# A change to a kernel

A Trainium2 kernel in Tile. Each change is traced through the code before it is run; then its result is given, and at the end why.

## The inputs

From the reference program:

~~~python
D_MODEL = 1024
BATCH = 1
SEQ = 256
DEPTH = 2
DEC_BATCH = 8
DEC_SEQ = 8
PAST_LEN = 2048
PAGE_SIZE = 128
N_MIXERS = 2
N_LAYERS_A = (DEPTH + 1) // 2
N_LAYERS_B = DEPTH // 2
EPS = 1e-6
D_A = 2 * D_MODEL
G_A = 8
DG_A = D_A // G_A
CHUNK_A = 128
H_B = 8
DK_B = D_MODEL // 8
DV_B = 2 * D_MODEL // H_B
D_B = H_B * DV_B
QK_B = 2 * H_B * DK_B
PROJ_B = QK_B + 2 * D_B + 2 * H_B
CONV_B = 4
CHUNK_B = 64
F_BIAS_INIT = 3.0
D_FF = 2816
CONV_F = 3
kernel_name = "hybrid_gmlp_mlstm_convffn_step"
_drawn_inputs = setup_inputs
def setup_inputs(seed: int = 0) -> dict:
    key = jax.random.key(seed)
    ks = jax.random.split(key, 32)
    def nrm(k, shape, scale):
        return jax.random.normal(k, shape, jnp.float32) * scale
    return {
        "x_prompt": nrm(ks[0], (BATCH, SEQ, D_MODEL), 1.0),
        "x_sample": nrm(ks[1], (DEC_BATCH, DEC_SEQ, D_MODEL), 1.0),
        "state_mlstm_C": nrm(ks[2], (N_LAYERS_B, DEC_BATCH, H_B, DK_B, DV_B), 0.1),
        "state_mlstm_n": nrm(ks[3], (N_LAYERS_B, DEC_BATCH, H_B, DK_B), 0.5),
        "state_mlstm_m": nrm(ks[4], (N_LAYERS_B, DEC_BATCH, H_B), 1.0),
        "state_mlstm_conv": nrm(ks[5], (N_LAYERS_B, DEC_BATCH, CONV_B - 1, QK_B), 1.0),
        "state_ffn_conv": nrm(ks[6], (DEPTH, DEC_BATCH, CONV_F - 1, D_FF), 1.0),
        "norm_mix_g": 1.0 + nrm(ks[7], (DEPTH, D_MODEL), 0.02),
        "norm_ffn_g": 1.0 + nrm(ks[8], (DEPTH, D_MODEL), 0.02),
        "final_norm_g": 1.0 + nrm(ks[9], (D_MODEL,), 0.02),
        "a_w_in": nrm(ks[10], (N_LAYERS_A, D_MODEL, 2 * D_A), D_MODEL ** -0.5),
        "a_ln_g": 1.0 + nrm(ks[11], (N_LAYERS_A, D_A), 0.02),
        "a_ln_b": nrm(ks[12], (N_LAYERS_A, D_A), 0.02),
        "a_w_s": nrm(ks[13], (N_LAYERS_A, G_A, CHUNK_A, CHUNK_A), CHUNK_A ** -0.5),
        "a_b_s": 1.0 + nrm(ks[14], (N_LAYERS_A, G_A, CHUNK_A), 0.1),
        "a_w_out": nrm(ks[15], (N_LAYERS_A, D_A, D_MODEL), D_A ** -0.5),
        "b_w_in": nrm(ks[16], (N_LAYERS_B, D_MODEL, PROJ_B), D_MODEL ** -0.5),
        "b_conv_w": nrm(ks[17], (N_LAYERS_B, CONV_B, QK_B), CONV_B ** -0.5),
        "b_conv_b": nrm(ks[18], (N_LAYERS_B, QK_B), 0.02),
        "b_bias_i": nrm(ks[19], (N_LAYERS_B, H_B), 0.1),
        "b_bias_f": F_BIAS_INIT + nrm(ks[20], (N_LAYERS_B, H_B), 0.5),
        "b_gn_g": 1.0 + nrm(ks[21], (N_LAYERS_B, D_B), 0.02),
        "b_w_out": nrm(ks[22], (N_LAYERS_B, D_B, D_MODEL), D_B ** -0.5),
        "f_w_up": nrm(ks[23], (DEPTH, D_MODEL, 2 * D_FF), D_MODEL ** -0.5),
        "f_conv_w": nrm(ks[24], (DEPTH, CONV_F, D_FF), CONV_F ** -0.5),
        "f_conv_b": nrm(ks[25], (DEPTH, D_FF), 0.02),
        "f_w_down": nrm(ks[26], (DEPTH, D_FF, D_MODEL), D_FF ** -0.5),
    }
def setup_inputs(seed=0):
    import zlib
    import numpy as np
    out = dict(_drawn_inputs(seed))
    spreads = {}
    factors = {'final_norm_g': 2.845, 'a_ln_g': 2.909, 'a_ln_b': 2.906, 'b_gn_g': 6.943, 'f_conv_b': 3.72}
    for name, (base, spread) in spreads.items():
        noise = np.random.default_rng([zlib.crc32(name.encode()), seed]).standard_normal(out[name].shape)
        drawn = base * np.exp(spread * noise) if base else spread * noise
        out[name] = __import__('jax').numpy.asarray(drawn.astype(out[name].dtype))
    for name, factor in factors.items():
        out[name] = (out[name] * factor).astype(out[name].dtype)
    return out
~~~

## The kernel

This version passes the check below. Parts that the changes do not touch are left out, as marked.

~~~python
from contextlib import ExitStack, contextmanager
import numpy as np
import concourse.bass as bass
import concourse.bacc as bacc
import concourse.tile as tile
from concourse import mybir
from concourse.bass_isa import ReduceOp
from concourse.bass_utils import run_bass_kernel_spmd
F32 = mybir.dt.float32
F32R = mybir.dt.float32r
AF = mybir.ActivationFunctionType
ALU = mybir.AluOpType
MULT, ADD, SUB, MAX = ALU.mult, ALU.add, ALU.subtract, ALU.max
P = 128
EPS = 1e-6
TP = 256
NB, NS = 8, 8
T = TP + NB * NS
D = 1024
KD = D // P
DA = 2048
KA = DA // P
NH = 8
DK = 128
DV = 256
DFF = 2816
KF = DFF // P
CW = DV + 2
HV = 160
TURNED = range(1, NH - 1)
V_MIX, V_FFN, V_FIN, V_GN, V_LG, V_LB, V_CB, V_FB, V_FW, V_CW = 0, 16, 32, 40, 56, 72, 88, 104, 148, 280
NVEC = V_CW + 64
def halves(t):
    return t.rearrange("p (a b) -> p a b", a=2)
def parity(x):
    return x.rearrange("p (b a) -> p a b", a=2)
def weave(t):
    return t.rearrange("p (a b) -> p b a", a=2)
def weave_v(t):
    return t[:, :, :CW // 2].rearrange("p a b -> p b a")
class Net:
    def __init__(self, nc, tc, I, O):
        self.nc, self.tc, self.I, self.O = nc, tc, I, O
    def pin(self, ins):
        self.tc.keep_in_program_order(ins)
    strict = False
    def behind(self, ins, first):
        self.tc.add_manual_dep(ins.ins, first.ins.name, mybir.DependencyInfo(
            mybir.DependencyClass.NoSync, mybir.DependencyReason.DATA), reason="behind")
    def hold(self, ins):
        if self.strict:
            self.pin(ins)
        return ins
    def mm(self, out, lhsT, rhs, start, stop, skip=False):
        self.pin(self.nc.tensor.matmul(out, lhsT, rhs, start=start, stop=stop, skip_group_check=skip))
    def tr(self, out, in_, ident):
        self.pin(self.nc.tensor.transpose(out, in_, ident))
    def mm3(self, out, ah, al, bh, bl, start, stop):
        self.mm(out, ah, bh, start, False)
        self.mm(out, ah, bl, False, False)
        self.mm(out, al, bh, False, stop)
    def weights(self):
        I = self.I
        q = []
        def add(w, b, *groups, k0=0):
            for kn in groups:
                q.append((w, b, k0, kn))
                k0 += kn
        add(I["a_wv"], 0, 4)
# ... lines 70 to 80 left out
        def ffn(l):
            for b in range(2 * KF):
                add(I["f_up"][l], b, 8)
            for b in range(KD):
                add(I["f_dn"][l], b, 8, 7, 7)
# ... lines 86 to 103 left out
    AHEAD, SPLIT_AHEAD = 4, 1
    low_last = False
    EARLY_OUT = {(4, 5): (0, 1), (5, 3): (2,), (5, 5): (3, 4), (6, 3): (5,), (6, 5): (6, 7)}
    def prefetch(self, n, m):
        nc = self.nc
        while len(self.loaded) < min(n, len(self.wq)):
            w, b, k0, kn = self.wq[len(self.loaded)]
            raw = self.wraw.tile([P, 8, P], F32, tag="raw", name="raw")
# ... lines 112 to 119 left out
        while len(self.halved) < min(m, len(self.wq)):
# ... lines 121 to 123 left out
            wh = self.wsp.tile([P, 8, P], F32R, tag="wh", name="wh")
            wl = self.wsp.tile([P, 8, P], F32R, tag="wl", name="wl")
# ... lines 126 to 142 left out
    def behind_split(self):
        with self.tc.issue_after(self.last_split.ins), self.tc.issue_after(self.last_low.ins):
            yield
    def take(self):
        i = self.used
        self.prefetch(i + 1 + self.AHEAD, i + 1 + self.SPLIT_AHEAD)
        self.used += 1
        wl = self.halved[i]
        self.halved[i] = None
        return wl, self.wq[i][3]
    def chunk(self, ps, rhs, first, last, part=None, mid=None):
        if part is None:
            (wh, wl), kn = self.take()
# ... lines 156 to 168 left out
    def block(self, kt, rhs, ps=None, mid=None):
        if ps is None:
            ps = self.psm.tile([P, 512], F32, tag="pm", name="pm")
        done = 0
        while done < kt:
            kn = self.wq[self.used][3]
            self.chunk(ps, lambda k: rhs(done + k), done == 0, done + kn == kt, mid=mid)
            done += kn
        return ps
# ... lines 178 to 201 left out
    def vec(self, c):
        return self.xv[:, c:c + 1] if c < 16 else self.vecs[:, c:c + 1]
    def norm_block(self, m, gcol):
        nc = self.nc
        x, h, l = self.xT[:, m, :], self.xh[:, m, :], self.xl[:, m, :]
        if gcol != V_MIX:
            x, h, l = parity(x), halves(h), halves(l)
        g = self.vec(gcol + m)
        self.hold(nc.scalar.activation(h, x, AF.Copy, scale=g))
        self.hold(nc.vector.scalar_tensor_tensor(l, x, g, h.bitcast(F32), op0=MULT, op1=SUB))
    def square_block(self, m, keep=False):
        nc = self.nc
        x = self.xT[:, m, :]
        if m == 0:
            self.acc = self.tp.tile([P, T], F32, tag="acc", name="acc", bufs=2)
            nc.scalar.activation(self.acc, x, AF.Square)
        else:
            self.sq = self.tp.tile([P, T], F32, tag="sq", name="sq", bufs=2)
            self.sq_made = nc.scalar.activation(self.sq, x, AF.Square)
            if not keep:
                self.acc_made = nc.vector.tensor_tensor(self.acc, self.acc, self.sq, op=ADD)
    def tokens(self, a, t):
        return a[:, (0, P, T - P)[t]:(P, TP, T)[t]]
    def norm_mean(self):
        nc = self.nc
        B = T // 32
        tr = self.tp.tile([P, T], F32, tag="sq", name="trn", bufs=2)
        u = self.tp.tile([P, B], F32, tag="nu", name="nu", bufs=2)
        w = self.tp.tile([64, B], F32, tag="nw", name="nw", bufs=2)
        self.r = self.tp.tile([P, B + 2], F32, tag="nr", name="nr", bufs=2)
# ... lines 232 to 238 left out
    def norm_cols(self, copy):
        r = self.r
        copy(r[:32, T // 32:], r[:32, T // 32 - 2:T // 32])
        self.rc = self.tp.tile([P, 3], F32, tag="rc", name="rc", bufs=2)
        for q in range(4):
            copy(self.rc[32 * q:32 * q + 32], r[:32, q::4])
    def norm_spread(self):
        nc = self.nc
        B = T // 32
        r = self.r[:, :B]
        nc.vector.tensor_copy(r[32:64], r[:32])
        nc.vector.tensor_copy(r[64:], r[:64])
        rb = self.tp.tile([P, T], F32, tag="rb", name="rb", bufs=1)
        self.rb_made = nc.vector.transpose(rb.rearrange("p (j b) -> p j b", b=32), r.unsqueeze(2).to_broadcast([P, B, 32]))
        self.rb = rb
    def x_rhs(self, k):
        return self.xh[:, k, :], self.xl[:, k, :]
    def residual(self, m, ps):
        x = self.xT[:, m, :]
        self.nc.vector.tensor_tensor(x, ps[:, :T], x, op=ADD)
    def residual_norm(self, m, ps, gcol):
        self.residual(m, ps)
        self.norm_block(m, gcol)
        self.square_block(m)
    def split_y(self, yh, yl, y):
        self.split(halves(yh), halves(yl), parity(y))
    def split(self, yh, yl, y):
        self.parts = (self.nc.scalar.copy(yh, y), self.nc.vector.tensor_tensor(yl, y, yh.bitcast(F32), op=SUB))
    def layer_a(self):
        nc, tc, I, O = self.nc, self.tc, self.I, self.O
        with tc.tile_pool(name="ya", bufs=1) as yp, tc.tile_pool(name="la", bufs=1) as lp:
            yh = yp.tile([P, KA, T], F32R, name="yh_a")
            yl = yp.tile([P, KA, T], F32R, name="yl_a")
            v = lp.tile([P, 2, DA], F32, name="v_a")
            vs = lp.tile([P, NH, P], F32, name="v_s")
            st = lp.tile([P, 2, 4, 6], F32, name="st_a")
            sts = lp.tile([P, 8, 6], F32, name="st_s")
            mv = lp.tile([P, 3, 2], F32, name="mv_a")
            ws = lp.tile([P, NH, P], F32, name="ws_a")
            wss = lp.tile([P, NH, P], F32, name="wss_a")
            bs = lp.tile([P, NH, P], F32, name="bs_a")
            rsum = lp.tile([P, NH, P], F32, name="rs_a")
            trit = lp.tile([P, P], F32, name="trit")
            bdt = lp.tile([P, 64], F32, name="bdt")
            xs = lp.tile([P, KD, P], F32R, name="xs_a")
            def x_in(k):
                c = slice(16 + k * T, 16 + k * T + T)
                self.hold(nc.sync.dma_start(self.xv[:, c], I["xv"][:, 2 * P:][:, c]))
            def x_parts(k):
                self.norm_block(k, V_MIX)
                nc.gpsimd.tensor_copy(xs[:, k, :64], self.xh[:, k, TP:T])
                nc.gpsimd.tensor_copy(xs[:, k, 64:], self.xl[:, k, TP:T])
# ... lines 291 to 315 left out
            def group(q, hooks, k=0):
                if q not in vps:
                    pool, tag = (self.psa, "pa") if q % 2 else (self.psm, "pm")
                    vps[q] = [pool.tile([P, 512], F32, tag=tag, name="pv_a") for _ in range(3)]
                self.natural(vps[q], xs, hooks, k)
            folded = {}
            def v_fold(q):
                ps = vps[q]
                tmp = folded[q] = lp.tile([P, 2, P], F32, tag="vs", name="vs_a", bufs=2)
                s4 = ps[2].rearrange("p (a b f) -> p a b f", a=2, b=2)
                for par, r, o in ((0, slice(64, P), slice(0, 64)), (1, slice(0, 64), slice(64, P))):
                    nc.scalar.copy(tmp[r], s4[o, :, par, :])
                    nc.vector.tensor_tensor(tmp[r], s4[r, :, par, :], tmp[r], op=ADD)
            def v_out(q):
                cs = slice(q * 512, (q + 1) * 512)
                if q not in folded:
                    v_fold(q)
                ps, tmp = vps.pop(q), folded.pop(q)
                vq = vs[:, 2 * q:2 * q + 2, :]
                for t, src, vv, out in ((0, ps[0], v[:, 0, cs], st[:, 0, q, :]), (1, ps[1], v[:, 1, cs], st[:, 1, q, :]),
                                        (2, tmp, vq, sts[:, q, :])):
                    nc.scalar.activation(vv, src, AF.Gelu_apprx_tanh, scale=self.rc[:, t:t + 1])
                    nc.vector.bn_stats(out, vv if t < 2 else vv.rearrange("p a f -> p (a f)"))
            def squares():
                with tc.issue_after(self.last_split.ins):
                    for m in range(KD - 4, KD):
                        self.square_block(m)
            def rows_in(k):
                if k + 4 < KD:
                    x_in(k + 4)
                if k + 1 < KD:
                    x_parts(k + 1)
                if k > 3:
                    with tc.issue_after(self.last_split.ins):
                        self.square_block(k - 4)
# ... lines 351 to 360 left out
            def spread():
                with tc.issue_after(low.ins):
                    self.norm_spread()
# ... lines 364 to 367 left out
            ve = lp.tile([P, 3], F32, name="ve_a")
            rs = lp.tile([P, 3], F32, name="rstd_a")
            def v_stats():
                for r, o in ((slice(64, P), slice(0, 64)), (slice(0, 64), slice(64, P))):
                    nc.scalar.copy(sts[r, 4:, :], sts[o, :4, :])
                for t in range(3):
                    nc.vector.bn_aggr(mv[:, t, :], st[:, t] if t < 2 else sts)
                nc.vector.tensor_scalar(ve, mv[:, :, 1], EPS, None, op0=ADD)
                nc.gpsimd.tensor_tensor(rs, ve, self.mhalf.to_broadcast([P, 3]), op=ALU.pow)
                self.ve_made = nc.vector.scalar_tensor_tensor(ve, mv[:, :, 0], -1.0, rs, op0=MULT, op1=MULT)
            def normalise(q):
                for t in range(3):
                    vv = v[:, t, q * 512:(q + 1) * 512] if t < 2 else vs[:, 2 * q:2 * q + 2, :]
                    nc.scalar.activation(vv, vv, AF.Identity, scale=rs[:, t:t + 1], bias=ve[:, t:t + 1])
            gains = []
            def gains_in(q):
                cs = slice(q * 512, (q + 1) * 512)
                gB = lp.tile([P, 512], F32, tag="gB", name="gB", bufs=2)
                bB = lp.tile([P, 512], F32, tag="bB", name="bB", bufs=2)
                for par, r in enumerate((slice(64, P), slice(0, 64))):
                    self.pin(nc.sync.dma_start(gB[r], I["a_ln_g"][par:par + 1, cs].to_broadcast([64, 512])))
                    self.pin(nc.sync.dma_start(bB[r], I["a_ln_b"][par:par + 1, cs].to_broadcast([64, 512])))
                gains.append((gB, bB))
            def v_rows(q):
                cs = slice(q * 512, (q + 1) * 512)
                gB, bB = gains[q]
                halves = (slice(64, P), slice(0, 64))
                with tc.issue_after(self.acc_made.ins):
                    nc.vector.tensor_tensor(gB, gB, vs[:, 4 * q:4 * q + 4, :].rearrange("p a f -> p (a f)"), op=MULT)
                nc.vector.tensor_tensor(bB, bB, gB, op=ADD)
                for par, r in enumerate(halves):
                    nc.sync.dma_start(O["chunk_v"][par, :, cs], bB[r])
            us, ms = {}, {}
            def mix(b):
                g = b // 2
                pm = self.psa.tile([P, 512], F32, tag="pa", name="pmix")
# ... lines 404 to 410 left out
                b2 = lp.tile([P, 1, P], F32, tag="b2", name="b2", bufs=2)
                with tc.issue_after(self.ve_made.ins):
                    nc.vector.scalar_tensor_tensor(b2, rsum[:, g:g + 1, :], self.vec(V_LB + b), bs[:, g:g + 1, :], op0=MULT, op1=ADD)
                y = self.tp.tile([P, T], F32, tag="yf", name="y_a", bufs=2)
# ... lines 415 to 426 left out
            for b in range(16):
# ... lines 428 to 430 left out
                t = lp.tile([P, T], F32, tag="ur", name="ur", bufs=2)
                nc.vector.tensor_tensor(halves(t), parity(ps[:, :T]), halves(self.rb), op=MULT)
                u = lp.tile([P, T], F32, tag="u", name="u", bufs=6)
# ... lines 434 to 453 left out
    def ffn(self, l, gnext):
        nc, tc, I, O = self.nc, self.tc, self.I, self.O
        NPAD = 2 + TP + 10 * NB
        NC = NPAD - 2
        with tc.tile_pool(name=f"yf{l}", bufs=1) as yp, tc.tile_pool(name=f"lf{l}", bufs=1) as lp:
            yh = yp.tile([P, KF, T], F32R, name=f"yh_f{l}")
            yl = yp.tile([P, KF, T], F32R, name=f"yl_f{l}")
            stt = self.fst[l]
            nst = lp.tile([P, KF, 18], F32, name=f"fns{l}")
            pads = []
            for i in range(3):
                pd = lp.tile([P, NPAD], F32, name=f"fpad{l}_{i}")
# ... lines 466 to 468 left out
            def conv(b, ps):
# ... lines 470 to 477 left out
                cv = lp.tile([P, NC], F32, tag="cv", name="fcv", bufs=3)
# ... lines 479 to 482 left out
                gl = lp.tile([P, T], F32, tag="gl", name="fgl", bufs=4)
# ... lines 484 to 487 left out
            def gate(b, ps):
                gl = gls.pop(b)
                y = self.tp.tile([P, T], F32, tag="yf", name="y_f", bufs=2)
                nc.vector.tensor_tensor(y, ps[:, :T], self.rb, op=MULT)
                nc.vector.tensor_tensor(y, y, gl, op=MULT)
                self.split_y(yh[:, b, :], yl[:, b, :], y)
# ... lines 494 to 517 left out
    def final(self, block, lp):
        nc, O = self.nc, self.O
        xg = lp.tile([P, KD, T], F32, name="xg")
        def gain(m, c=slice(0, T)):
            return nc.scalar.activation(xg[:, m, c], self.xT[:, m, c], AF.Copy, scale=self.vec(V_FIN + m))
# ... lines 523 to 527 left out
        ps = block(last)
        x = self.xT[:, last, :]
        sq = self.tp.tile([P, T], F32, tag="sq", name="sq", bufs=2)
        pcs = [self.psa.tile([P, 512], F32, tag="pa", name="pc") for _ in range(3)]
        ms = self.tp.tile([P, 3], F32, tag="ms", name="msf", bufs=2)
        rc = self.tp.tile([P, 3], F32, tag="rc", name="rcf", bufs=2)
        cols = [slice(0, P), slice(P, TP), slice(TP, T)]
        rows = {}
        def turn(t, m0, m1):
            if t not in rows:
                pool, tag = ((self.psm, "pm"), (self.psa, "pa"))[t]
                rows[t] = [pool.tile([P, 512], F32, tag=tag, name="pt") for _ in range(2)]
            for m in range(m0, m1):
                self.tr(rows[t][m // 4][:, m % 4 * P:(m % 4 + 1) * P], xg[:, m, cols[t]], self.ident)
        def power(a, z):
            nc.gpsimd.tensor_tensor(rc[:, a:z], ms[:, a:z], self.mhalf.to_broadcast([P, z - a]), op=ALU.pow)
# ... lines 544 to 558 left out
        y = lp.tile([P, 2, D], F32, name="y_p")
        def out(t, a, z, make):
            b, o = a // 512, a % 512
            self.pin(make(y[:, t, a:z], rows[t][b][:, o:o + z - a], rc[:, t:t + 1]))
            nc.sync.dma_start(O["y"][:, D * t + a:D * t + z], y[:, t, a:z])
# ... lines 564 to 567 left out
        pb = self.psm.tile([P, 512], F32, tag="pm", name="pb")
        self.mm(pb[:, :64], rc[:, 2:3].to_broadcast([P, P]), self.ident[:, 64:], True, True)
        ys = lp.tile([P, KD, 64], F32, name="y_s")
        self.pin(nc.vector.tensor_tensor(ys, xg[:, :, TP:], pb[:, :64].unsqueeze(1).to_broadcast([P, KD, 64]), op=MULT))
        nc.sync.dma_start(O["y"][:, 2 * D:], ys)
    def layer_b(self):
        nc, tc, I, O = self.nc, self.tc, self.I, self.O
        mm, mm3 = self.mm, self.mm3
        NPAD = 3 + TP + 11 * NB
        NC = NPAD - 3
        KSC = DK ** -0.5
        with ExitStack() as ctx:
            lp = ctx.enter_context(tc.tile_pool(name="lb", bufs=1))
            stt, mk = self.bst, self.mk
            nst = lp.tile([P, 16, 27], F32, name="bns")
            gnh = lp.tile([P, 16], F32, name="gnh")
            colsT = lp.tile([P, 3, 96], F32, name="cols")
            X = lp.tile([P, 392], F32R, name="X")
            sel = lp.tile([P, P], F32R, name="sel")
            mo = lp.tile([8, 9], F32, name="mo")
            pads = []
            for i in range(3):
                pd = lp.tile([P, NPAD], F32, name=f"bpad{i}")
                nc.gpsimd.memset(pd[:, 0:3], 0.0)
                pads.append(pd)
            def seg(x):
                return x.rearrange("p (b s) -> p b s", s=NS)
            def pairs(x):
                return x.rearrange("p (j e) -> p j e", e=16)
            def apart(x):
                return x.rearrange("p (j e) -> p j e", e=32)[:, :, :16]
            def sample(x):
                return x[:, TP:NC].rearrange("p (b e) -> p b e", e=11)[:, :, 3:]
            def sample_q(h):
                q = S[h]["q"][0]
                return sample(q) if h < NH - 1 else seg(q[:, TP:T])
            def twice(x):
                return sample(x).unsqueeze(1).to_broadcast([P, 2, NB, NS])
            def gates(rp):
                bif, rst, selr = self.bif, self.rst, self.selr
                RS = rp.tile([P, 384], F32, name="RS")
# ... lines 609 to 611 left out
                def row(name, n=T):
                    return rp.tile([8, n], F32, name=name)
                b, m, aM, g = [row("g" + str(i)) for i in range(4)]
                zi, az = [rp.tile([40, T], F32, name=n) for n in ("zi", "az")]
# ... lines 616 to 619 left out
                pg = self.psa.tile([P, 512], F32, tag="pa", name="pg")
                pz = self.psa.tile([P, 512], F32, tag="pa", name="pz")
                grh, grl = [rp.tile([P, T], F32R, name=n) for n in ("grh", "grl")]
                def shares():
                    for k in range(0, KD, 4):
                        for j in range(4):
                            mm(pg[32 * j:32 * j + 32, :T], self.wg[:, k + j, :], self.xT[:, k + j, :], k == 0, k > 0, skip=True)
                    self.split(grh, grl, pg[:, :T])
                def add_up():
                    for g_ in (grh, grl):
                        mm(pz[:, :T], self.gsum, g_, g_ is grh, g_ is grl)
# ... lines 631 to 666 left out
                ML = M[:, TP + NS - 1::NS]
# ... lines 668 to 695 left out
                pt = self.psm.tile([P, 512], F32, tag="pm", name="pt")
# ... lines 697 to 702 left out
            S = [dict() for _ in range(NH)]
            Y = {}
            def qk_epi(h, j, ps):
# ... lines 706 to 714 left out
                cv = lp.tile([P, NC], F32, tag="cv", name="bcv", bufs=2)
# ... lines 716 to 719 left out
                th = lp.tile([P, NC], F32, tag="th", name="bth", bufs=2)
                s["th"] = nc.scalar.activation(th, cv, AF.Tanh, scale=0.5)
                qs = lp.tile([P, 384], F32, tag="qs", name="qs", bufs=2)
                n = TP if h == NH - 1 else NC
                s["q_"] = nc.vector.scalar_tensor_tensor(qs[:, :n], th[:, :n], 1.0, cv[:, :n], op0=ADD, op1=MULT),
                if n < NC:
                    s["q_"] += nc.vector.scalar_tensor_tensor(seg(qs[:, TP:T]), sample(th), 1.0, sample(cv), op0=ADD, op1=MULT),
                    if j:
                        nc.scalar.copy(qs[:, T:384], qs[:, TP:T])
                        s["ks2"] = qs[:, TP:384]
                nm = "kh" if j else "qh"
                n = P if j else TP
                hh = lp.tile([P, n], F32R, tag=nm, name=nm, bufs=1)
                ll = lp.tile([P, n], F32R, tag=nm + "l", name=nm + "l", bufs=1)
                if j:
                    self.split(hh, ll, qs[:, :n])
                else:
                    self.split_y(hh, ll, qs[:, :n])
                s["hi"] = self.parts[0]
                if j and h < NH - 1:
                    s["ks2"] = lp.tile([P, P], F32, tag="ks2", name="ks2", bufs=2)
                    nc.scalar.copy(s["ks2"].rearrange("p (i b e) -> p i b e", i=2, e=NS), twice(qs))
                    if h in TURNED:
                        turn(h, 0, s["ks2"][:, :64])
                s["qk"[j]] = (qs, hh, ll)
                return self.parts[1]
            def v_epi(h, j, ps):
                vT = lp.tile([P, 384], F32, tag="vT", name="vTb", bufs=2)
                n = TP if h in TURNED else T
                made = nc.scalar.copy(vT[:, :n], ps[:, :n])
                if n == T:
                    made = nc.scalar.copy(vT[:, T:384], ps[:, TP:T])
                if h == 1 and not j:
                    self.behind(S[h]["th"], made)
                if n < T:
                    turn(h, 1 + j, ps[:, TP:T])
                S[h].setdefault("vT", []).append(vT)
            def turn(h, i, x):
                s = S[h]
                if not i:
                    s["kv"] = lp.tile([P, 2, 3, 32], F32, tag="kv", name="kv", bufs=2)
                    s["nat"] = lp.tile([P, 3, P], F32, tag="nat", name="nat", bufs=2)
                s.setdefault("turns", []).append(nc.vector.transpose(s["kv"][:, :, i, :], x))
                a, z = ((0, 1), None, (1, 3))[i] or (0, 0)
                for c in range(2) if z else ():
                    for q in range(0, P, 32):
                        s.setdefault("gathers", []).append(
                            nc.gpsimd.tensor_copy(s["nat"][32 * c:32 * c + 32, a:z, q:q + 32], s["kv"][q:q + 32, c, a:z, :]))
                if not i:
                    nc.gpsimd.tensor_copy(s["nat"][64:, 0, :], s["nat"][:64, 0, :])
            def rows_in(h):
                mb = hp.tile([P, 392], F32, tag="Mb", name="Mb", bufs=3)
                nc.sync.dma_start(mb, I["rows"][h:h + 1, :].to_broadcast([P, 392]))
                S[h]["rows"] = mb
            def scores(h):
# ... lines 775 to 777 left out
                pb = s["rows"] if h else self.psa.tile([P, 512], F32, tag="pa", name="pMb")
                sc = self.psa.tile([P, 512], F32, tag="pa", name="psc")
                mm3(sc[:, :TP], kh, kl, weave(qh), weave(ql), True, True)
                mm(sc[:, TP:384], k[:, P:TP], q[:, P:TP], True, True)
                mm(sc[:, 384:448], s["ks2"], sample_q(h), True, True)
                if not h:
                    mm(pb[:, :392], sel, X, True, True)
                w = hp.tile([P, 448], F32, tag="w", name="w", bufs=1)
# ... lines 786 to 798 left out
                if not h:
                    dec = hp.tile([P, NB], F32, name="dec")
# ... lines 801 to 803 left out
                Pf = hp.tile([P, 448], F32, tag="Pf", name="Pf", bufs=1)
                Ph = hp.tile([P, 384], F32R, tag="Ph", name="Ph", bufs=1)
                Pl = hp.tile([P, 384], F32R, tag="Pl", name="Pl", bufs=1)
# ... lines 807 to 811 left out
                both = Ps.rearrange("p i (j e) -> p i j e", e=32)[:, :, :, :16]
                s["Ps"] = nc.scalar.copy(both[64:], both[:64]), self.parts[1]
                s["P"] = (Ph, Pl, dec)
            def v_nat(h):
                s = S[h]
                n = 2 if h in TURNED else 3
                pv = [self.psa.tile([P, 512], F32, tag="pa", name="pv") for _ in range(n - 1)]
                dsts = [halves(pv[t // 2][:, (t % 2) * DV:(t % 2 + 1) * DV]) for t in range(n)]
                if n < 3:
                    dsts.append(s["nat"][:, 1:])
                for t in range(n):
                    for e in range(2):
                        self.tr(dsts[t][:, e], s["vT"][e][:, t * P:(t + 1) * P], self.ident)
                for t in range(3):
                    dst = dsts[t]
                    sc = self.rc[:, t:t + 1]
                    a = slice(0, P if t < n else 64)
                    made = nc.scalar.activation(vh[a, t, :, :P], dst[a], AF.Copy, scale=sc[a])
                    if t == n:
                        self.behind(made, s["Ps"][0])
                    r, out = (a, vl[:, t, :, :P]) if t < 2 else (slice(64, P) if t < n else a, vh[64:, t, :, :P])
                    low = nc.vector.scalar_tensor_tensor(out, dst[r], sc[r], vh[r, t, :, :P].bitcast(F32), op0=MULT, op1=SUB)
                    if t == 1:
                        self.v_low = low
                    else:
                        self.v_last = low
                if h == 1:
                    for first in S[0]["yh"]:
                        self.behind(first, made)
                nc.scalar.copy(vb[:, :, :P], vh[:, 2, :, :P])
                self.vb_made = nc.scalar.copy(vb[:32, :, :P], vh[32:64, 2, :, :P])
            def v_first(h):
                return nc.scalar.copy(vh[32:64, 2, :, :P], vh[:32, 2, :, :P])
            def k_nat(h):
                s = S[h]
                ks = s["k"][0]
                pool, tag = (self.psm, "pm") if 0 < h < NH - 1 else (self.psa, "pa")
                pk = pool.tile([P, 512], F32, tag=tag, name="pk")
                for t in range(2 if h in TURNED else 3):
                    self.tr(pk[:, t * P:(t + 1) * P], ks[:, t * P:(t + 1) * P] if t < 2 else s["ks2"], self.ident)
                kgh = hp.tile([P, 2, P], F32R, tag="kgh", name="kgh", bufs=1)
                kgl = hp.tile([P, 2, P], F32R, tag="kgl", name="kgl", bufs=1)
                kgs = hp.tile([P, 2, P], F32R, tag="kgs", name="kgs", bufs=1)
                kgz = hp.tile([P, NB, P], F32R, tag="kgz", name="kgz", bufs=1)
                g = colsT[:, 2, 32 + h:33 + h]
                src = s["nat"][:, 0] if h in TURNED else pk[:, 2 * P:3 * P]
                for i, (r, o) in enumerate(((slice(0, 32), slice(32, 64)), (slice(32, 64), slice(0, 32)))):
                    made = nc.scalar.activation(kgs[:, i, :], src, AF.Copy, scale=g)
                    if h in TURNED:
                        self.behind(made, s["Ps"][0])
                    s["ks"] = nc.vector.scalar_tensor_tensor(kgs[o, i, :], src[r], g[r], kgs[r, i, :].bitcast(F32), op0=MULT, op1=SUB)
                s["kg"] = (kgh, kgl, kgs, kgz)
                if h < NH - 1:
                    k_mask(h)
                def prompt():
                    self.kg_parts = []
                    for t in range(2):
                        g = colsT[:, t, 32 + h:33 + h]
                        src = pk[:, t * P:(t + 1) * P]
                        self.kg_parts.append(nc.scalar.activation(kgh[:, t, :], src, AF.Copy, scale=g))
                        self.kg_parts.append(nc.vector.scalar_tensor_tensor(kgl[:, t, :], src, g, kgh[:, t, :].bitcast(F32), op0=MULT, op1=SUB))
                if h < NH - 1:
                    prompt()
                return prompt
            def k_mask(h):
                _, _, kgs, kgz = S[h]["kg"]
                if h == NH - 1:
                    for b in range(NB):
                        self.behind(nc.scalar.activation(kgz[:, b, :], kgs[:, b // 4, :].bitcast(F32), AF.Copy, scale=mk[:, b:b + 1]), self.dn_made)
                    return
                for i in (0, 4):
                    nc.gpsimd.tensor_tensor(kgz[:, i:i + 4, :], kgs[:, i // 4, :].bitcast(F32).unsqueeze(1).to_broadcast([P, 4, P]),
                                            mk[:, i:i + 4].unsqueeze(2).to_broadcast([P, 4, P]), op=MULT)
            def state_in(h):
                S[h].setdefault("C", [])
                for i in range(4) if h else (len(S[h]["C"]),):
                    C0 = lp.tile([P, 2, CW], F32, tag="C0", name="C0", bufs=8)
                    nc.sync.dma_start(C0, I["C0"][h, :, 2 * i:2 * i + 2, :])
                    S[h]["C"].append(C0)
            def inter(h):
                s = S[h]
                s["num2"] = self.psa.tile([P, 512], F32, tag="pa", name="num")
                for c in range(2):
                    for j in range(4):
                        b = 2 * j + c
                        z = NS + 32 * b - NS * c
                        mm(s["num2"][32 * j:32 * j + 32, :CW], Qz[:, z:z + 32], s["C"][j][:, c, :], c == 0, False, skip=True)
            def numer(h):
                s = S[h]
                Ph, Pl, dec = s["P"]
                num = [self.psa.tile([P, 512], F32, tag="pa", name="num") for _ in range(2)] + [s["num2"]]
# ... lines 903 to 912 left out
            def stats(h, between=None):
# ... lines 914 to 918 left out
                for t in range(3):
                    self.dn_made = nc.scalar.activation(dn[:, t:t + 1], num[t][:, DV:DV + 1], AF.Abs)
                    if h == NH - 1:
                        self.behind(self.dn_made, first)
                bst = hp.tile([P, 3, 6], F32, tag="bstat", name="bstat", bufs=1)
                for t in range(3):
                    made = nc.vector.bn_stats(bst[:, t, :], num[t][:, :DV])
                    if h == NH - 1:
                        self.behind(made, self.kg_parts[3])
                    nc.vector.bn_aggr(mv[:, t, :], bst[:, t:t + 1, :])
                rd = hp.tile([P, 3], F32, tag="rd", name="rd", bufs=1)
                nc.vector.tensor_tensor(rd, dn, colsT[:, :, 64 + h], op=MAX)
                t1 = hp.tile([P, 3], F32, tag="t1", name="t1", bufs=1)
                nc.vector.scalar_tensor_tensor(t1, rd, EPS, rd, op0=MULT, op1=MULT)
                self.t_made = nc.vector.scalar_tensor_tensor(t1, t1, 1e-36, mv[:, :, 1], op0=MAX, op1=ADD)
                sl = hp.tile([P, 3], F32, tag="sl", name="sl", bufs=1)
                raised = nc.gpsimd.tensor_tensor(sl, t1, self.mhalf.to_broadcast([P, 3]), op=ALU.pow)
                if h + 1 in TURNED:
                    self.behind(S[h + 1]["turns"][0], self.t_made)
                    self.behind(S[h + 1]["gathers"][0], raised)
                s["norm"] = num, mv, sl
                if between:
                    between()
                    normed(h)
            def normed(h):
                src, mv, sl = S[h].pop("norm")
                nb = hp.tile([P, 3], F32, tag="nb", name="nb", bufs=1)
                made = nc.vector.scalar_tensor_tensor(nb, mv[:, :, 0], -1.0, sl, op0=MULT, op1=MULT)
                if h == NH - 1:
                    self.pin(made)
                for t in range(3):
                    if h == NH - 1 and t:
                        scaled = nc.vector.tensor_scalar(hn[:, t, :], src[t][:, :DV], mv[:, t, 0:1], sl[:, t:t + 1], op0=SUB, op1=MULT)
                        if t == 2:
                            self.behind(scaled, made)
                    else:
                        nc.scalar.activation(hn[:, t, :], src[t][:, :DV], AF.Identity, scale=sl[:, t:t + 1], bias=nb[:, t:t + 1])
                return made
            def state_prompt(h):
                s = S[h]
                kgh, kgl, _, _ = s["kg"]
                pc = self.psa.tile([P, 512], F32, tag="pa", name="pCp")
                for t in range(2):
                    mm3(pc[:, :CW], kgh[:, t, :], kgl[:, t, :], weave_v(vh[:, t]), weave_v(vl[:, t]), t == 0, t == 1)
                Cp = hp.tile([P, CW], F32, tag="Cp", name="Cp", bufs=1)
                nc.scalar.copy(Cp, pc[:, :CW])
                nc.sync.dma_start(O["Cp"][h], Cp)
            def state_sample(h, i, later=False):
# ... lines 967 to 969 left out
                pcs = [pool.tile([P, 512], F32, tag=tag, name="pcs") for pool, tag in
# ... lines 971 to 974 left out
                def update():
                    for u in range(2):
                        b = 2 * i + u
                        made = nc.vector.scalar_tensor_tensor(C0[:, u, :], C0[:, u, :], dec[:, b:b + 1], pcs[u][:, :CW], op0=MULT, op1=ADD)
                    nc.sync.dma_start(O["Cs"][h, :, 2 * i:2 * i + 2, :], C0)
                    return made
                return update if later else update()
            def o_epi(h, j, ps):
                o = lp.tile([P, T], F32, tag="ob", name="o_b", bufs=1)
                made = nc.vector.tensor_tensor(o, ps[:, :T], self.rb, op=MULT)
                th = lp.tile([P, T], F32, tag="tho", name="th_o", bufs=4)
                nc.scalar.activation(th, o, AF.Tanh, scale=0.5)
                S[h].setdefault("o", []).append(th)
                return made
            def finish(h):
                s = S[h]
                yh = hp.tile([P, 2, T], F32R, tag="yhb", name="yhb", bufs=6)
                yl = hp.tile([P, 2, T], F32R, tag="ylb", name="ylb", bufs=6)
                for e in range(2):
                    pt = self.psa.tile([P, 512], F32, tag="pa", name="phn")
# ... lines 995 to 997 left out
                    y = self.tp.tile([P, T], F32, tag="yf", name="y_b", bufs=2)
# ... lines 999 to 1006 left out
                    s.setdefault("yl", []).append(nc.vector.scalar_tensor_tensor(l2, yp, g, h2.bitcast(F32), op0=MULT, op1=SUB))
                    Y[2 * h + e] = (yh[:, e, :], yl[:, e, :])
            def early(h, r):
                for m in self.EARLY_OUT.get((h, r), ()):
                    self.residual(m, self.block(8, lambda k: Y[k]))
            with tc.tile_pool(name="rows", bufs=1) as rp:
                gates(rp)
            hp = ctx.enter_context(tc.tile_pool(name="hb", bufs=1))
            vh = hp.tile([P, 3, 2, HV], F32R, name="vh")
            vl = hp.tile([P, 2, 2, HV], F32R, name="vl")
            vb = hp.tile([P, 2, HV], F32R, name="vb")
            Qz = hp.tile([P, NS + 32 * NB], F32, name="Qz")
            Ps = hp.tile([P, 2, P], F32R, name="Ps")
            hn = hp.tile([P, 3, DV], F32, name="hn")
# ... lines 1021 to 1028 left out
            for i in range(2):
                dns.append(hp.tile([P, 3], F32, name=f"dn{i}"))
                mvs.append(hp.tile([P, 3, 2], F32, name=f"mv{i}"))
            def blk():
                return self.block(KD, self.x_rhs)
            part, done = {}, {}
            def begin(m):
                new = m not in part
                if new:
                    part[m], done[m] = self.psm.tile([P, 512], F32, tag="pm", name="pm"), 8
                n = self.wq[self.used][3]
                self.chunk(part[m], lambda k: Y[done[m] + k], new, False)
                done[m] += n
            for h in range(NH):
# ... lines 1043 to 1045 left out
                if h:
                    ps = S[h].pop("ps") if h == 1 else blk()
                    if h == 2:
                        self.behind(self.last_low, S[1]["Pl"])
                        for low in (*S[0]["yl"], S[1]["ks"]):
                            self.behind(low, self.last_low)
                    qk_epi(h, 0, ps)
                    early(h, 0)
                    ps = blk()
                    if h == 1:
                        self.behind(self.last_split, S[0]["hi"])
                    qk_epi(h, 1, ps)
                    if h == 1:
# ... lines 1059 to 1134 left out
            def between():
                with tc.issue_after(self.t_made.ins):
                    self.prefetch(0, self.used + 2)
                self.behind(self.last_split, self.vb_made)
                o_epi(h, 0, ps)
# ... lines 1140 to 1142 left out
            o_epi(h, 1, self.block(KD, self.x_rhs, self.psa.tile([P, 512], F32, tag="pa", name="pm")))
# ... lines 1144 to 1160 left out
    def run(self):
        nc, tc, I, O = self.nc, self.tc, self.I, self.O
        with tc.tile_pool(name="const", bufs=1) as cp, tc.tile_pool(name="xp", bufs=1) as xp, \
                tc.tile_pool(name="wraw", bufs=4) as wraw, tc.tile_pool(name="wsp", bufs=3) as wsp, \
                tc.tile_pool(name="tp", bufs=2) as tp, \
                tc.tile_pool(name="psm", bufs=3, space=bass.MemoryType.PSUM) as psm, \
                tc.tile_pool(name="psa", bufs=5, space=bass.MemoryType.PSUM) as psa:
            self.wraw, self.wsp, self.tp, self.psm, self.psa = wraw, wsp, tp, psm, psa
            xw = xp.tile([P, 2 * P + 16 + KD * T], F32, name="xT")
            self.w0, self.xv = xw[:, :2 * P].rearrange("p (k e) -> p k e", e=P), xw[:, 2 * P:]
            self.xT = self.xv[:, 16:].rearrange("p (k t) -> p k t", k=KD)
            self.xh = xp.tile([P, KD, T], F32R, name="xh")
            self.xl = xp.tile([P, KD, T], F32R, name="xl")
            self.vecs = cp.tile([P, NVEC], F32, name="vecs")
            self.ident = cp.tile([P, P], F32, name="ident")
            self.ones = cp.tile([P, P], F32, name="ones")
            self.mhalf = cp.tile([P, 1], F32, name="mhalf")
            self.fst = [cp.tile([P, KF, 16], F32, name=f"fst{l}") for l in range(2)]
            self.bst = cp.tile([P, 16, 24], F32, name="bst")
            self.bif = cp.tile([40, 1 + NB], F32, name="bif")
            self.rst = cp.tile([40, 2, T], F32, name="rst")
            self.selr = cp.tile([P, P], F32, name="selr")
            self.mk = cp.tile([P, NB], F32, name="mk")
            self.gate = cp.tile([P, 2 * P], F32, name="gate")
            self.wg = cp.tile([P, KD, 32], F32, name="wg")
            self.gsum = cp.tile([P, P], F32R, name="gsum")
# ... lines 1187 to 1191 left out
            warm = cp.tile([P, 1], F32, name="warm")
            nc.scalar.activation(warm, self.mhalf, AF.Gelu_apprx_tanh)
            nc.vector.memset(self.ones, 1.0)
            self.onesr = cp.tile([P, P], F32R, name="onesr")
            nc.gpsimd.memset(self.onesr.bitcast(F32), 1.0)
            pw = psa.tile([P, 512], F32, tag="pa", name="pw")
# ... lines 1198 to 1211 left out
def _blocks(w, order=None):
    K, N = w.shape
    b = w.reshape(K // P, P, N // P, P).transpose(2, 1, 0, 3)
    return np.ascontiguousarray(b if order is None else b[order])
def _cols(v):
    return v.reshape(-1, P).T
def _lay_out(i):
# ... lines 1219 to 1231 left out
    a["a_wss"] = np.ascontiguousarray(np.tile(ws[:, :NS, :NS].transpose(2, 0, 1), (NB, 1, NB)))
# ... lines 1233 to 1257 left out
    C = i["state_mlstm_C"][0]
# ... lines 1259 to 1282 left out
_OUTS = dict(y=(P, KD * T), chunk_v=(2, 64, NH * P), f_state=(2, P, KF, 18), b_state=(P, 16, 27), Cp=(NH, P, CW),
             Cs=(NH, P, NB, CW), m=(8, 9))
def kernel(**inputs):
    arrays = _lay_out({k: np.asarray(v) for k, v in inputs.items()})
    nc = bacc.Bacc("TRN2", target_bir_lowering=False, num_devices=1)
    I = {k: nc.dram_tensor("in_" + k, v.shape, F32, kind="ExternalInput").ap() for k, v in arrays.items()}
    I["rows"] = nc.dram_tensor("rows", (NH, 392), F32).ap()
    O = {k: nc.dram_tensor("out_" + k, s, F32, kind="ExternalOutput").ap() for k, s in _OUTS.items()}
# ... lines 1291 to 1306 left out
~~~

## The check

Each version is built for the chip and then run in the instruction-level simulator with its race detector on. The run must end, and the outputs must be finite and agree with the reference within bounds. A version can fail by a data race, a semaphore race, a deadlock, NaN or inf, wrong values, a read of memory that it has not written, or a refusal by the build. The simulator fills memory that was never written with NaN and refuses most reads of bytes that still belong to an earlier tile. Tile gives a tile its slot at its first write; tiles of one tag take their slots in the order in which the code first writes them, while other ready work may be reordered; a deadlock over slots is found when the kernel is built.

## Change 1, to the kernel above

~~~diff
--- before.py
+++ after.py
@@ -47,6 +47,9 @@
     def behind(self, ins, first):
         self.tc.add_manual_dep(ins.ins, first.ins.name, mybir.DependencyInfo(
             mybir.DependencyClass.NoSync, mybir.DependencyReason.DATA), reason="behind")
+    def in_order(self, *row):
+        for first, ins in zip(row, row[1:]):
+            self.behind(ins, first)
     def hold(self, ins):
         if self.strict:
             self.pin(ins)
@@ -739,34 +742,28 @@
                 if j and h < NH - 1:
                     s["ks2"] = lp.tile([P, P], F32, tag="ks2", name="ks2", bufs=2)
                     nc.scalar.copy(s["ks2"].rearrange("p (i b e) -> p i b e", i=2, e=NS), twice(qs))
-                    if h in TURNED:
-                        turn(h, 0, s["ks2"][:, :64])
                 s["qk"[j]] = (qs, hh, ll)
                 return self.parts[1]
             def v_epi(h, j, ps):
                 vT = lp.tile([P, 384], F32, tag="vT", name="vTb", bufs=2)
-                n = TP if h in TURNED else T
-                made = nc.scalar.copy(vT[:, :n], ps[:, :n])
-                if n == T:
+                made = nc.scalar.copy(vT[:, :T], ps[:, :T])
+                if h not in TURNED:
                     made = nc.scalar.copy(vT[:, T:384], ps[:, TP:T])
                 if h == 1 and not j:
                     self.behind(S[h]["th"], made)
-                if n < T:
-                    turn(h, 1 + j, ps[:, TP:T])
                 S[h].setdefault("vT", []).append(vT)
-            def turn(h, i, x):
+                if h in TURNED and j:
+                    turn(h)
+            def turn(h):
                 s = S[h]
-                if not i:
-                    s["kv"] = lp.tile([P, 2, 3, 32], F32, tag="kv", name="kv", bufs=2)
-                    s["nat"] = lp.tile([P, 3, P], F32, tag="nat", name="nat", bufs=2)
-                s.setdefault("turns", []).append(nc.vector.transpose(s["kv"][:, :, i, :], x))
-                a, z = ((0, 1), None, (1, 3))[i] or (0, 0)
-                for c in range(2) if z else ():
+                kv = lp.tile([P, 2, 3, 32], F32, tag="kv", name="kv", bufs=1)
+                s["nat"] = lp.tile([P, 3, P], F32, tag="nat", name="nat", bufs=1)
+                s["turns"] = [nc.vector.transpose(kv[:, :, i, :], x)
+                              for i, x in enumerate((s["ks2"][:, :64], s["vT"][0][:, TP:T], s["vT"][1][:, TP:T]))]
+                for c in range(2):
                     for q in range(0, P, 32):
-                        s.setdefault("gathers", []).append(
-                            nc.gpsimd.tensor_copy(s["nat"][32 * c:32 * c + 32, a:z, q:q + 32], s["kv"][q:q + 32, c, a:z, :]))
-                if not i:
-                    nc.gpsimd.tensor_copy(s["nat"][64:, 0, :], s["nat"][:64, 0, :])
+                        nc.gpsimd.tensor_copy(s["nat"][32 * c:32 * c + 32, :, q:q + 32], kv[q:q + 32, c])
+                nc.gpsimd.tensor_copy(s["nat"][64:, 0, :], s["nat"][:64, 0, :])
             def rows_in(h):
                 mb = hp.tile([P, 392], F32, tag="Mb", name="Mb", bufs=3)
                 nc.sync.dma_start(mb, I["rows"][h:h + 1, :].to_broadcast([P, 392]))
@@ -827,10 +824,10 @@
                     sc = self.rc[:, t:t + 1]
                     a = slice(0, P if t < n else 64)
                     made = nc.scalar.activation(vh[a, t, :, :P], dst[a], AF.Copy, scale=sc[a])
-                    if t == n:
-                        self.behind(made, s["Ps"][0])
+                    s.setdefault("hi_parts", []).append(made)
                     r, out = (a, vl[:, t, :, :P]) if t < 2 else (slice(64, P) if t < n else a, vh[64:, t, :, :P])
                     low = nc.vector.scalar_tensor_tensor(out, dst[r], sc[r], vh[r, t, :, :P].bitcast(F32), op0=MULT, op1=SUB)
+                    s.setdefault("lo_parts", []).append(low)
                     if t == 1:
                         self.v_low = low
                     else:
@@ -838,7 +835,12 @@
                 if h == 1:
                     for first in S[0]["yh"]:
                         self.behind(first, made)
-                nc.scalar.copy(vb[:, :, :P], vh[:, 2, :, :P])
+                vb_first = nc.scalar.copy(vb[:, :, :P], vh[:, 2, :, :P])
+                if h in TURNED:
+                    y, hi, k = S[h - 1]["yh"], s["hi_parts"], s["kg_parts"]
+                    self.in_order(y[0], s["ks_hi"][0], y[1], hi[0], hi[1], s["ks_hi"][1], hi[2], k[0], k[2], vb_first)
+                    y, lo = S[h - 1]["yl"], s["lo_parts"]
+                    self.in_order(y[0], y[1], s["ks_lo"][0], lo[0], s["ks_lo"][1], lo[2], lo[1], k[1], k[3])
                 self.vb_made = nc.scalar.copy(vb[:32, :, :P], vh[32:64, 2, :, :P])
             def v_first(h):
                 return nc.scalar.copy(vh[32:64, 2, :, :P], vh[:32, 2, :, :P])
@@ -857,9 +859,9 @@
                 src = s["nat"][:, 0] if h in TURNED else pk[:, 2 * P:3 * P]
                 for i, (r, o) in enumerate(((slice(0, 32), slice(32, 64)), (slice(32, 64), slice(0, 32)))):
                     made = nc.scalar.activation(kgs[:, i, :], src, AF.Copy, scale=g)
-                    if h in TURNED:
-                        self.behind(made, s["Ps"][0])
+                    s.setdefault("ks_hi", []).append(made)
                     s["ks"] = nc.vector.scalar_tensor_tensor(kgs[o, i, :], src[r], g[r], kgs[r, i, :].bitcast(F32), op0=MULT, op1=SUB)
+                    s.setdefault("ks_lo", []).append(s["ks"])
                 s["kg"] = (kgh, kgl, kgs, kgz)
                 if h < NH - 1:
                     k_mask(h)
@@ -872,6 +874,7 @@
                         self.kg_parts.append(nc.vector.scalar_tensor_tensor(kgl[:, t, :], src, g, kgh[:, t, :].bitcast(F32), op0=MULT, op1=SUB))
                 if h < NH - 1:
                     prompt()
+                    s["kg_parts"] = self.kg_parts
                 return prompt
             def k_mask(h):
                 _, _, kgs, kgz = S[h]["kg"]
@@ -932,10 +935,7 @@
                 nc.vector.scalar_tensor_tensor(t1, rd, EPS, rd, op0=MULT, op1=MULT)
                 self.t_made = nc.vector.scalar_tensor_tensor(t1, t1, 1e-36, mv[:, :, 1], op0=MAX, op1=ADD)
                 sl = hp.tile([P, 3], F32, tag="sl", name="sl", bufs=1)
-                raised = nc.gpsimd.tensor_tensor(sl, t1, self.mhalf.to_broadcast([P, 3]), op=ALU.pow)
-                if h + 1 in TURNED:
-                    self.behind(S[h + 1]["turns"][0], self.t_made)
-                    self.behind(S[h + 1]["gathers"][0], raised)
+                nc.gpsimd.tensor_tensor(sl, t1, self.mhalf.to_broadcast([P, 3]), op=ALU.pow)
                 s["norm"] = num, mv, sl
                 if between:
                     between()
@@ -944,6 +944,8 @@
                 src, mv, sl = S[h].pop("norm")
                 nb = hp.tile([P, 3], F32, tag="nb", name="nb", bufs=1)
                 made = nc.vector.scalar_tensor_tensor(nb, mv[:, :, 0], -1.0, sl, op0=MULT, op1=MULT)
+                for x in S[h + 1]["turns"] if h + 1 in TURNED else ():
+                    self.behind(x, made)
                 if h == NH - 1:
                     self.pin(made)
                 for t in range(3):
@@ -1045,6 +1047,8 @@
                     rows_in(h)
                 if h:
                     ps = S[h].pop("ps") if h == 1 else blk()
+                    if h - 1 in TURNED:
+                        self.behind(S[h - 1]["kg_parts"][2], self.last_split)
                     if h == 2:
                         self.behind(self.last_low, S[1]["Pl"])
                         for low in (*S[0]["yl"], S[1]["ks"]):
~~~

### Trace

1. The hunks in order.
 - `in_order(*row)` is new. For each neighbouring pair it calls `self.behind(ins, first)`.
 - `qk_epi` loses its call of `turn`.
 - `v_epi` copies all T=320 columns into `vT` for every head, and calls `turn(h)` once, at `j == 1`, for h in 1..6.
 - `turn` allocates `kv` and `nat` with `bufs=1` instead of 2. It makes three transposes, eight gathers and one copy.
 - `v_nat` drops the edge to `s["Ps"][0]` and fills `hi_parts` and `lo_parts`. For h in 1..6 it adds two `in_order` rows.
 - `k_nat` drops its edge to `Ps` and fills `ks_hi`, `ks_lo` and `s["kg_parts"]`.
 - `stats` loses the edges on `turns[0]` and `gathers[0]`.
 - `normed(h)` puts each of `S[h + 1]["turns"]` behind `nb`.
 - The head loop puts `S[h - 1]["kg_parts"][2]` behind `last_split`.

2. Bounds and sources of the moved reads. `vT` is `[P, 384]`, and `made = nc.scalar.copy(vT[:, :T], ps[:, :T])` writes columns 0..319. `turn` reads `vT[0][:, TP:T]`, which is 256..319, 64 columns written just before. `S[h].setdefault("vT", []).append(vT)` now stands ahead of the call, so at `j == 1` the list has both entries. `s["ks2"][:, :64]` is written in `qk_epi(h, 1)` by `nc.scalar.copy`. With two `vT` tiles per head and `bufs=2`, both are live at that point. No unwritten read arises here.

3. Shapes in `turn`. `kv[:, :, i, :]` is [128, 2, 32], or 64 elements, matching each source. The gather source `kv[q:q + 32, c]` is [32, 3, 32] and the destination `nat[32c:32c+32, :, q:q+32]` is [32, 3, 32]. With c=0,1 and q=0,32,64,96, `nat[:64]` is covered for all three indices. The last copy fills `nat[64:, 0, :]` from `nat[:64, 0, :]`, 64 partitions each. Readers: `k_nat` reads `s["nat"][:, 0]` on all 128 partitions, and `v_nat` reads `dst[a]` with `a = slice(0, 64)` at t=2. All are written. The operands are SBUF for GpSimd, which is legal. The Trainium skill's GPSIMD page warns that consecutive Pool instructions do not synchronise cores. The last copy reads partitions that other cores wrote, but these are tracked tile accesses, and Tile draws the wait.

4. Does one buffer of `kv` or `nat` race or block? `kv` of head h+1 is first written by a transpose and must follow the eight gathers of head h, which depend only on head h's transposes. `nat` of head h+1 must follow the reads in `k_nat(h)` and `v_nat(h)`. Tile orders such reuse, so no race. Whether the code traces those reads before `turn(h+1)` depends on left-out lines of the head loop, so this point stays open and the verdict does not rest on it.

5. New names. `normed(h)` needs `S[h + 1]["turns"]`, now made in `v_epi(h+1, 1)` instead of `qk_epi(h+1, 1)`. `v_nat` needs `ks_hi` and `kg_parts` from `k_nat(h)`. The call order lies in left-out lines, so both remain open.

6. Now the direction of the edges. `behind(self, ins, first)` makes `ins` follow `first`. `in_order(a, b, c)` zips (a, b) and (b, c) as `first, ins`, so b follows a and c follows b. This is a chain in list order.

7. The high-part row for h=1, the first trip, since `TURNED = range(1, NH - 1)` is 1..6. With `y = S[0]["yh"]`, the edges are:
 - `ks_hi[0]` behind `y[0]`
 - `y[1]` behind `ks_hi[0]`
 - `hi[0]` behind `y[1]`
 - `hi[1]` behind `hi[0]`
 - `ks_hi[1]` behind `hi[1]`
 - `hi[2]` behind `ks_hi[1]`
 - `k[0]` behind `hi[2]`
 - `k[2]` behind `k[0]`
 - `vb_first` behind `k[2]`

 So `hi[2]` transitively follows `y[0]` and `y[1]` of head 0.

8. Does an older edge say the reverse? The context lines just above, unchanged, are `if h == 1:` / `for first in S[0]["yh"]:` / `self.behind(first, made)`. Here the loop's `first` is passed as `ins`, so each `S[0]["yh"]` instruction must follow `made`. At that point `made` is the value from the last trip of `for t in range(3)`, the activation at t=2. That same object was appended by `s.setdefault("hi_parts", []).append(made)`, and so is `hi[2]`. Nothing reassigns `made` between the loop and the edge.

9. Together at h=1: `y[0]` waits for `hi[2]`; `hi[2]` for `ks_hi[1]`; that for `hi[1]`; that for `hi[0]`; that for `y[1]`; that for `ks_hi[0]`; that for `y[0]`. The ring is closed. A shorter one is `y[1]` → `hi[2]` → `ks_hi[1]` → `hi[1]` → `hi[0]` → `y[1]`. Could the two uses name different objects? Both are `S[0]["yh"]`: `S[h - 1]` with h=1 is `S[0]`. The appending line in `finish` is left out, but the old loop hands its members to `behind`, so they are instructions. No priority choice escapes, because every edge is mandatory for the scheduler: neither `y[0]` nor `hi[2]` ever becomes ready.

10. Middle and last trips, h=3 and h=6: the guard `if h == 1` is false, so the chain runs from `S[2]["yh"]` or `S[5]["yh"]` with no printed reverse edge. The low row at h=1 starts at `S[0]["yl"]`. The h=2 edges put `S[0]["yl"]` and `S[1]["ks"]` behind `last_low`, itself behind `S[1]["Pl"]`, and no printed edge returns from `Pl` to that row. The low row shows no ring.

11. The edge of `S[h - 1]["kg_parts"][2]` behind `last_split` delays a ScalarE part until a weight split. It closes no ring by itself in the printed lines; the splitting code is left out. Dropping the `Ps` edges removes only ordering hints of class NoSync, while data dependencies remain tracked, so no race follows.

12. Weighing. The certain fault is the ring at head 1 between `self.behind(first, made)` and the new row from `y[0]` through `hi[2]`. It exists on every schedule and is met while the build schedules the kernel, before anything runs. The open points on call order and single slots rank below it. The forecast is a deadlock found by the build.

Verdict before the run: it deadlocks (chance of passing: 4 in 100).

### Result

The version deadlocked.

~~~text
DeadlockException: Deadlock detected!
Tile Mb_6075 (needed by I-6076, InstDMACopy from kernel.py::769) is waiting for a slot of tag 'Mb' (without tag= or offset=, a tile's tag is its name) of pool 'hb' (bufs=3); all of that tag's slots are held by Mb_4998, Mb_5383, Mb_5659.
Tile wh_5664 (needed by I-5666, InstTensorCopy from kernel.py::141) is waiting for a slot of tag 'wh' (without tag= or offset=, a tile's tag is its name) of pool 'wsp' (bufs=3); all of that tag's slots are held by wh_5437, wh_5510, wh_5578.
Tile raw_5712 (needed by I-5713, InstDMACopy from kernel.py::121) is waiting for a slot of tag 'raw' (without tag= or offset=, a tile's tag is its name) of pool 'wraw' (bufs=4); all of that tag's slots are held by raw_5435, raw_5508, raw_5576, raw_5662.
If the tiles on a line above must be live at the same time, raise bufs= for their tag or give some of them another tag.
  line 1295, in kernel: with tile.TileContext(nc) as tc:
~~~

## Trying a fix

Steps 8 and 9 found the ring. The message lists its likely downstream stalls: Mb_6075 lacks one of 3 slots, wh_5664 one of 3, raw_5712 one of 4. The new row already orders head 0's yh, so the older reverse edge must go.

~~~diff
--- before.py
+++ after.py
@@ -833,7 +833,4 @@
                     else:
                         self.v_last = low
-                if h == 1:
-                    for first in S[0]["yh"]:
-                        self.behind(first, made)
                 vb_first = nc.scalar.copy(vb[:, :, :P], vh[:, 2, :, :P])
                 if h in TURNED:
~~~

Without the reverse edge, head 1 runs its row from `y[0]` to `vb_first` as heads 2 to 6 do. Data dependencies stay tracked. The remaining risk is the low row: at head 1 it starts with `S[0]["yl"]`, which waits for `last_low` of head 2, so the PSUM tiles read by `lo` and `k` stay held longer. Left-out lines decide whether a second ring over slots hides there; a pass is somewhat more likely than not. Chance of passing: 62 in 100.

The patched version passed the check.

The run confirms that opening the ring at head 1 is enough, and that the low row hides no second deadlock; the patched version was not run on a chip. The patch cures the fault and keeps the whole change, giving up the older order that held head 0's `yh` back. "must go" is too strong: sparing head 1 the edges that lead from `y` to `hi[2]` would also open the ring.

## Why change 1 failed

The rule that decides the case comes from the code's `behind`: its edges are mandatory, so together with the data dependencies and the waits for slots they must form no cycle. Before the change no row ran from `S[0]["yh"]` to the activations of `v_nat(1)`, so the loop under `if h == 1` had no opposing edge. The full tags are symptoms, and the hint to raise `bufs=` would not open the cycle.

On a chip. The build stops while the instructions are being ordered, so no program exists and nothing reaches a chip.

The trace in hindsight. Steps 8 and 9 decided it: the older edge was set against the new row, and `made` was shown to be the object stored as `hi[2]`. The row's nine edges in step 7 recount correctly. Step 4 is wrong that the gathers of head h depend only on that head's transposes: they also write `nat`, whose single slot must first be released by the reads of head h-1. Steps 4 and 5 left call order and the single slots of `kv` and `nat` open; the patched version keeps `bufs=1`, `S[h + 1]["turns"]` and the reads of `ks_hi` and `kg_parts` for heads 1 to 6 and passes, so these do not deadlock. Step 9 rests on what `finish`, partly left out, stores in `yh`, inferred from its use in `behind`; the pass after removing that edge bears it out.

To carry over. When a change adds a chain of manual ordering edges, list the manual edges already on the same instructions, look for a path back through them, the data dependencies and the waits for slots, follow each variable to the object it holds, and walk the first head separately where an older guard such as `if h == 1` applies.
